# A change to a kernel

A Trainium2 kernel in raw Bass. Each change is traced through the code before it is run; then its result is given, and at the end why.

## The inputs

From the reference program:

~~~python
D_MODEL = 1024
BATCH = 1
SEQ = 512
DEPTH = 2
DEC_BATCH = 8
DEC_SEQ = 8
PAST_LEN = 4096
PAGE_SIZE = 128
N_A_LAYERS = (DEPTH + 1) // 2
N_C_LAYERS = DEPTH // 2
POOL_WINDOWS = (2, 4, 8, 16)
POOL_GROUPS = len(POOL_WINDOWS)
POOL_WIDTH = D_MODEL // 2
POOL_GW = POOL_WIDTH // POOL_GROUPS
POOL_BUF = max(POOL_WINDOWS) - 1
MLSTM_HEADS = 4
MLSTM_WIDTH = D_MODEL // 2
MLSTM_HD = MLSTM_WIDTH // MLSTM_HEADS
MLSTM_CHUNK = 64
CONV_W = 4
MIX_A = POOL_WIDTH + MLSTM_WIDTH
IN_A = 2 * POOL_WIDTH + 5 * MLSTM_WIDTH + 2 * MLSTM_HEADS
NSA_HEADS = 16
NSA_HD = D_MODEL // NSA_HEADS
NSA_KV = 4
NSA_REP = NSA_HEADS // NSA_KV
NSA_WIDTH = NSA_HEADS * NSA_HD
KVW = NSA_KV * NSA_HD
IN_C = NSA_WIDTH + 6 * KVW + 3 * NSA_HEADS + NSA_WIDTH
CMP_STRIDE = 16
CMP_BLOCK = 2 * CMP_STRIDE
SEL_BLOCK = 64
SEL_TOP = 16
WINDOW = 512
ROPE_THETA = 500000.0
ROPE_DIM = NSA_HD // 4
Q_BLOCK = 16
NEG = -1e30
FORCE = 1e4
EPS = 1e-6
kernel_name = "hybrid_pool_mlstm_nsa_decode_step"
~~~

The reference program's inputs, by name, type and shape:

~~~text
x_prompt: float32 [1, 512, 1024]
x_sample: float32 [8, 8, 1024]
c_prompt: float32 [1, 1024]
c_sample: float32 [8, 1024]
state_pool: float32 [1, 8, 15, 512]
state_conv: float32 [1, 8, 3, 1024]
state_C: float32 [1, 8, 4, 128, 128]
state_n: float32 [1, 8, 4, 128]
state_m: float32 [1, 8, 4]
cache_cmp_k: float32 [1, 320, 128, 4, 64]
cache_cmp_v: float32 [1, 320, 128, 4, 64]
cache_sel_k: float32 [1, 320, 128, 4, 64]
cache_sel_v: float32 [1, 320, 128, 4, 64]
cache_win_k: float32 [1, 8, 512, 4, 64]
cache_win_v: float32 [1, 8, 512, 4, 64]
page_table: int32 [8, 32]
a_norm: float32 [1, 1024]
a_ada_w: float32 [1, 1024, 3072]
a_ada_b: float32 [1, 3072]
a_w_in: float32 [1, 1024, 3592]
a_b_if: float32 [1, 8]
a_pool_w: float32 [1, 4, 128, 128]
a_pool_scale: float32 [1, 512]
a_conv_w: float32 [1, 4, 1024]
a_conv_b: float32 [1, 1024]
a_head_norm: float32 [1, 512]
a_w_out: float32 [1, 1024, 1024]
c_norm: float32 [1, 1024]
c_ada_w: float32 [1, 1024, 3072]
c_ada_b: float32 [1, 3072]
c_w_in: float32 [1, 1024, 3632]
c_b_gate: float32 [1, 48]
c_cmp_k_pos: float32 [1, 32]
c_cmp_k_w1: float32 [1, 64, 64]
c_cmp_k_b1: float32 [1, 64]
c_cmp_k_w2: float32 [1, 64, 64]
c_cmp_v_pos: float32 [1, 32]
c_cmp_v_w1: float32 [1, 64, 64]
c_cmp_v_b1: float32 [1, 64]
c_cmp_v_w2: float32 [1, 64, 64]
c_w_out: float32 [1, 1024, 1024]
final_norm: float32 [1024]
~~~

## The kernel

This version passes the check below. Parts that the changes do not touch are left out, as marked.

~~~python
from contextlib import ExitStack
import numpy as np
import concourse.bass as bass
from concourse import mybir
F32 = mybir.dt.float32
I32 = mybir.dt.int32
ALU = mybir.AluOpType
ACT = mybir.ActivationFunctionType
AX = mybir.AxisListType
P = 128
D = 1024
KT = D // P
TP = 512
NB = 8
TS = 8
NS = NB * TS
NT = TP + NS
# ... lines 18 to 20 left out
HD = 128
# ... lines 22 to 26 left out
PAST = PAGES * P
# ... lines 28 to 36 left out
PS = 15 + TS
CL = 3 + TP
CS = 3 + TS
# ... lines 40 to 42 left out
def const_array():
    parts, at = [], 0
# ... lines 45 to 54 left out
    put("block_keep", ((s[:, None] // TS == s[None, :] // TS) & (s[:, None] <= s[None, :])).astype(float))
    put("batch_rows", (s[:, None] // TS == np.arange(NB)[None, :]).astype(float))
# ... lines 57 to 59 left out
    seg[TP::TS] = 0
# ... lines 61 to 64 left out
    half = DH // 8
# ... lines 66 to 74 left out
    tok = np.concatenate([np.arange(TP), PAST + np.tile(np.arange(TS), NB)])
# ... lines 76 to 88 left out
    put("row_token", np.stack([(s[:, None] == b * TS + rows_t[None, :]) for b in range(NB)], 1).reshape(NS, -1).astype(float))
# ... lines 90 to 96 left out
    new = np.stack([np.where((s[None, :] // TS == b) & (s[None, :] % TS <= rows_t[:, None]), 0.0, NEG)
# ... lines 98 to 124 left out
    parts, at = [], 0
# ... lines 126 to 164 left out
def weight_chunks(v):
# ... lines 166 to 172 left out
    kc, vc, ks, vs, kw, vw = (kv_columns(c, 1024 + 256 * n) for n in range(6))
    cols += [kc, vc, ks, kw, vs, vw, head_pairs(c[:, 0:1024]), head_pairs(c[:, 1024 + 1536 + 48:])]
# ... lines 175 to 188 left out
        self.at = {n: i + 1 for i, n in enumerate(self.names)}
# ... lines 190 to 199 left out
def build(nc, v):
    with ExitStack() as ctx:
        def sbuf(name, cols, dt=F32, parts=P):
            return ctx.enter_context(nc.sbuf_tensor(name, [parts, cols], dt))
        def sem(name):
            return ctx.enter_context(nc.semaphore(name))
# ... lines 206 to 213 left out
        ps = ctx.enter_context(nc.psum_tensor("ps", [P, 8, 512], F32))
        ident, ones, eps = fixed[:, 0:P], fixed[:, P:2 * P], fixed[:, 2 * P:2 * P + 1]
# ... lines 216 to 219 left out
        modC = mods[:, 216:432].rearrange("p (k b) -> p k b", b=9)
# ... lines 221 to 247 left out
        proj_done, proj_evac = sem("proj_done"), sem("proj_evac")
        ada_main, ada_parts = sem("ada_main"), sem("ada_parts")
        w_extra = sem("w_extra")
        w_ready = [sem(f"w_ready{i}") for i in range(RING)]
# ... lines 252 to 262 left out
        def project(pe, name, plan, moving, narrow, between=None, ready=None, each_step=None, halves_apart=None):
            seen = set()
            parts_at = [None]
            def add_parts():
# ... lines 267 to 271 left out
                for ct in range(4):
                    last = pe.matmul(out[:, 9 * ct:9 * ct + 9], adap[:, ct * P:ct * P + P], ada_sum, start=True, stop=True)
                last.then_inc(proj_done, 1)
            parts = 0
            for i, (chunk, kind, index) in enumerate(plan):
# ... lines 277 to 302 left out
                if kind == "F":
                    ct = index % 4
# ... lines 305 to 308 left out
                    for k, half, out in steps:
                        if each_step is not None:
                            each_step(i, k, half)
                        last = pe.matmul(out[:, 0:HT], w[:, k, ct * P:ct * P + P], moving[k][:, half * HT:half * HT + HT],
# ... lines 313 to 342 left out
        in_small, in_x, in_n, in_consts = sem("in_small"), sem("in_x"), sem("in_n"), sem("in_consts")
        in_first = sem("in_first")
# ... lines 345 to 374 left out
        class Norm:
            def __init__(self, name, mod, norm, h, sq, std, am):
                self.mod, self.norm, self.h, self.sq, self.std, self.am = mod, norm, h, sq, std, am
                self.squared, self.added = sem(name + "_squared"), sem(name + "_added")
                self.summed, self.rooted = sem(name + "_summed"), sem(name + "_rooted")
                self.scaled, self.h_prompt, self.h_sample = sem(name + "_scaled"), sem(name + "_hp"), sem(name + "_hs")
# ... lines 381 to 398 left out
        def norm_dve(dve, n, mod_evac=0):
# ... lines 400 to 411 left out
            for k in range(0, KT, 2):
                dve.tensor_tensor(n.h[:, k:k + 2], xT[:, k:k + 2], n.std.unsqueeze(1).to_broadcast([P, 2, NT]), ALU.mult).then_inc(n.scaled, 1)
            if mod_evac:
                dve.wait_ge(proj_evac, mod_evac)
            dve.scalar_tensor_tensor(out=n.am, in0=n.mod[:, 8:16, :], scalar=1.0,
                                     in1=n.norm.unsqueeze(2).to_broadcast([P, KT, 9]), op0=ALU.add, op1=ALU.mult).then_inc(n.scaled, 1)
            dve.drain()
            hs = n.h[:, :, TP:NT].rearrange("p k (b t) -> p k b t", b=NB)
            dve.tensor_tensor(hs, hs, n.am[:, :, 1:9].unsqueeze(3).to_broadcast([P, KT, NB, TS]), ALU.mult)
            dve.drain()
            dve.tensor_tensor(hs, hs, n.mod[:, 0:8, 1:9].unsqueeze(3).to_broadcast([P, KT, NB, TS]),
                              ALU.add).then_inc(n.h_sample, 1)
        nA = Norm("normA", modA, sm("a_norm"), hT, qk_, std, amod)
        csil_zero, csilu_done = sem("csil_zero"), sem("csilu_done")
        pads_done, conv_done, conv_free = sem("pads_done"), sem("conv_done"), sem("conv_free")
        pool_mm, gate_done = sem("pool_mm"), sem("gate_done")
        pool_in, pool_out, out_staged, outs = sem("pool_in"), sem("pool_out"), sem("out_staged"), sem("outs")
# ... lines 429 to 432 left out
        with nc.Block() as block:
# ... lines 434 to 486 left out
            def _(act):
# ... lines 488 to 499 left out
                def evac_ada(i, index, mod, bias):
# ... lines 501 to 504 left out
                    act.activation(adap, main, ACT.Copy).then_inc(ada_parts, 1)
                    act.wait_ge(proj_done, u0 + i + 1)
                    for ct in range(4):
                        k = 4 * index + ct
                        last = act.activation(mod[:, k, :], samp[:, 9 * ct:9 * ct + 9], ACT.Identity, bias=bias[:, k:k + 1])
# ... lines 510 to 517 left out
                for i, (chunk, kind, index) in enumerate(plan_a):
                    if i < 4:
                        continue
                    if kind == "A":
                        ours = chunk in W_ADA_A
                        evac_ada(i, index, modA if ours else modC, sm("a_ada_b" if ours else "c_ada_b"))
# ... lines 524 to 528 left out
                    if chunk in (W_QK, W_QK + 1):
                        act.activation(qkE[:, index, 3:3 + HT], main[:, 0:HT], ACT.Copy)
                        act.activation(qkE[:, index, 3 + HT:CL], samp[:, 0:TP - HT], ACT.Copy)
                        last = act.activation(qkE[:, index, CL:].rearrange("p (b j) -> p b j", b=NB)[:, :, 3:CS], s8, ACT.Copy)
                    elif chunk == W_POOL:
                        act.activation(xpE[:, index, 15:15 + HT], main[:, 0:HT], ACT.Copy)
                        act.activation(xpE[:, index, 15 + HT:PL], samp[:, 0:TP - HT], ACT.Copy)
                        last = act.activation(xpE[:, index, PL:].rearrange("p (b j) -> p b j", b=NB)[:, :, 15:PS], s8, ACT.Copy)
# ... lines 537 to 539 left out
                    elif chunk == W_V:
                        m = P if index < 4 else NS
                        last = act.activation(va[0:m, index, :, 0:HD], main[0:m, :].rearrange("p (h e) -> p h e", h=H), ACT.Copy)
# ... lines 543 to 557 left out
            def _(dve):
# ... lines 559 to 569 left out
                def conv(i):
# ... lines 571 to 575 left out
                    xs = qkE[:, i, CL:].rearrange("p (b j) -> p b j", b=NB)
# ... lines 577 to 579 left out
                    dve.tensor_scalar(ys, xs[:, :, 0:TS], cw[:, i, 0:1], cb[:, i:i + 1], ALU.mult, ALU.add)
                    for j in range(1, 4):
# ... lines 582 to 584 left out
                        last = dve.scalar_tensor_tensor(out=ys, in0=xs[:, :, j:j + TS], scalar=cw[:, i, j:j + 1],
# ... lines 586 to 632 left out
                dve.tensor_copy(cstage[:, :, 1:9, :], qkE[:, :, CL:].rearrange("p k (b j) -> p k b j", b=NB)[:, :, :, TS:CS]).then_inc(out_staged, 1)
                dve.tensor_copy(pstage[:, :, 0, :], xpE[:, :, TP:PL])
                dve.tensor_copy(pstage[:, :, 1:9, :], xpE[:, :, PL:].rearrange("p k (b j) -> p k b j", b=NB)[:, :, :, TS:PS]).then_inc(out_staged, 1)
# ... lines 636 to 660 left out
        KS = HD ** -0.5
        in_c, zeroed = sem("in_c"), sem("zeroed")
        win_out = sem("win_out")
        pe_m, act_m, dve_m = sem("pe_mlstm"), sem("act_mlstm"), sem("dve_mlstm")
        hs4 = range(H)
        PE = Order(["stats"] + [("kt", h) for h in hs4] + [n for h in hs4 for n in
                   [("bc", h)] + [("s", h, i) for i in range(5)] + [("pv", h, i) for i in range(5)] + [("cp", h)]
                   + [("cs", h, i) for i in range(3)]] + [("ht", h) for h in hs4])
# ... lines 669 to 679 left out
        with nc.Block() as block:
# ... lines 681 to 701 left out
            def _(pe):
                pe.wait_ge(act_m, AC["rows"])
                pe.wait_ge(dve_m, DV["rows"])
                for t in range(4):
                    pe.transpose(ps[:, 0, t * P:t * P + P], stat_in[:, t * P:t * P + P], ident)
                pe.transpose(ps[0:NS, 1, 0:P], stat_in[:, TP:NT], ident).then_inc(pe_m, PE.one("stats"))
                for h in hs4:
                    if h:
                        pe.wait_ge(dve_m, DV[("wgk", h - 1)])
                    for t in range(4):
                        pe.transpose(ps[:, 6, t * P:t * P + P], qk[:, 4 + h, t * P:t * P + P], ident)
                    pe.transpose(ps[0:NS, 7, 0:P], qk[:, 4 + h, TP:NT], ident).then_inc(pe_m, PE.one(("kt", h)))
                for h in hs4:
# ... lines 715 to 718 left out
                    pe.matmul(ps[:, 1, P:P + NB], head_rows[:, h, :], wi[:, TS - 1:NS:TS], start=True, stop=True)\
# ... lines 720 to 760 left out
                for h in hs4:
                    for t in range(4):
                        pe.transpose(ps[:, 2 * h, t * P:t * P + P], hm[:, t, h, :], ident)
                    pe.transpose(ps[:, 2 * h + 1, 0:NS], hm[0:NS, 4, h, :], ident[0:NS, 0:NS]).then_inc(pe_m, PE.one(("ht", h)))
            @block.scalar
            def _(act):
# ... lines 767 to 774 left out
                for h in hs4:
# ... lines 776 to 780 left out
                    for tt in range(5):
                        m = P if tt < 4 else NS
                        act.wait_ge(pe_m, PE[("pv", h, tt)])
                        act.activation(hm[0:m, tt, h, :], ps[0:m, 4 + tt % 2, 0:HD], ACT.Copy)
                        act.activation(den[0:m, tt * H + h:tt * H + h + 1], ps[0:m, 4 + tt % 2, HD:HD + 1], ACT.Copy)\
                            .then_inc(act_m, AC.one(("hm", h, tt)))
                    act.wait_ge(pe_m, PE[("cp", h)])
                    act.activation(cst[:, h, :], ps[:, 6, 0:129], ACT.Copy).then_inc(act_m, AC.one(("cp", h)))
# ... lines 789 to 791 left out
            def _(dve):
# ... lines 793 to 808 left out
                dve.tensor_tensor(t0[:, TP:NT:TS], t0[:, TP:NT:TS], m0, ALU.max)
# ... lines 810 to 814 left out
                m_last = Mrow[:, TP + TS - 1:NT:TS].unsqueeze(2).to_broadcast([H, NB, TS])
                dve.tensor_scalar(stat_in[64:64 + H, 0:TP], r[:, 0:TP], Mrow[:, TP - 1:TP], None, ALU.subtract)
                dve.tensor_tensor(stat_in[64:64 + H, TP:NT].rearrange(by_b, b=NB), r[:, TP:NT].rearrange(by_b, b=NB), m_last, ALU.subtract)
                dve.tensor_tensor(wi.rearrange(by_b, b=NB), m0.unsqueeze(2).to_broadcast([H, NB, TS]),
# ... lines 819 to 821 left out
                dve.tensor_copy(mst[:, 1:9], t1[:, TP + TS - 1:NT:TS]).then_inc(dve_m, DV.one("rows"))
# ... lines 823 to 826 left out
                for h in hs4:
                    dve.wait_ge(pe_m, PE[("kt", h)])
                    for t in range(4):
                        dve.tensor_scalar(wgk[:, t, h, :], ps[:, 6, t * P:t * P + P], stats[:, t, 64 + h:65 + h], KS, ALU.mult, ALU.mult)
                    dve.tensor_scalar(wgk[0:NS, 4, h, :], ps[0:NS, 7, 0:P], stats[0:NS, 4, 64 + h:65 + h], KS, ALU.mult, ALU.mult)\
# ... lines 832 to 840 left out
                def weights(h, st):
# ... lines 842 to 850 left out
                    dve.scalar_tensor_tensor(out=PTm[0:m, pt_at[st]:pt_at[st] + n], in0=ps[0:m, 2 + st % 2, 0:n], scalar=KS,
                                             in1=e[:, 0:n], op0=ALU.mult, op1=ALU.mult).then_inc(dve_m, DV.one(("p", h, st)))
                for h in hs4:
# ... lines 854 to 860 left out
                    dq = bass.AP(qz.tensor, qz.offset, [qz.ap[0], [NS + TS, NB], [1, TS]])
# ... lines 862 to 866 left out
                    dve.tensor_tensor(wgkz[0:NS], wgk[0:NS, 4, h, :].unsqueeze(1).to_broadcast([NS, NB, HD]),
                                      ca("batch_rows", NS).unsqueeze(2).to_broadcast([NS, NB, HD]), ALU.mult)\
# ... lines 869 to 890 left out
                dve.tensor_tensor(hm3, hm3, den.unsqueeze(2).to_broadcast([P, 5 * H, HD]), ALU.mult)
# ... lines 892 to 899 left out
                dve.tensor_tensor(hm3, hm3, ssq.unsqueeze(2).to_broadcast([P, 5 * H, HD]), ALU.mult).then_inc(dve_m, DV.one("hm"))
# ... lines 901 to 907 left out
        def residual(dve, name, mod, count, after=None):
            for i in range(count):
# ... lines 910 to 916 left out
                dve.tensor_tensor(s8, s8, mod[:, 16 + i, 1:9].unsqueeze(2).to_broadcast([P, NB, TS]), ALU.mult)
# ... lines 918 to 926 left out
        zT = take(KT * NT).rearrange("p (k n) -> p k n", k=KT)
# ... lines 928 to 978 left out
        nC = Norm("normC", modC, sm("c_norm"), hC, None, stdC, amC)
# ... lines 980 to 1011 left out
        in_d, swapped, roped, set_up = sem("in_d"), sem("swapped"), sem("roped"), sem("set_up")
        gate_sum, gate_sig, qblk_done = sem("gate_sum"), sem("gate_sig"), sem("qblk_done")
# ... lines 1014 to 1016 left out
        with nc.Block() as block:
# ... lines 1018 to 1058 left out
            def _(act):
# ... lines 1060 to 1066 left out
                for i, (chunk, kind, index) in enumerate(plan_c):
# ... lines 1068 to 1070 left out
                    if chunk in (W_CC, W_VV):
                        out = vv[:, index, :] if chunk == W_VV else (ccz[:, index, :] if index < 4 else cczs)
                        last = act.activation(out[0:m, :], main[0:m, :], ACT.Copy)
                    elif chunk is None:
                        last = act.activation(gates[0:m, index, :], main[0:m, 0:48], ACT.Copy)
                    else:
                        z = chunk in (W_ZC, W_ZC + 1)
                        out = kk[:, index, :] if chunk == W_KK else (zT if z else qT)[:, index, :]
                        f = ACT.Silu if z else ACT.Copy
# ... lines 1080 to 1085 left out
            def _(dve):
                dve.scalar_tensor_tensor(out=nC.am, in0=nC.mod[:, 8:16, :], scalar=1.0,
                                         in1=nC.norm.unsqueeze(2).to_broadcast([P, KT, 9]), op0=ALU.add, op1=ALU.mult)
                dve.wait_ge(nC.rooted, 3)
                for lo, hi in ((0, P), (P, 2 * P), (TP, NT), (2 * P, 3 * P), (3 * P, TP)):
                    dve.reciprocal(stdC[:, lo:hi], stdC[:, lo:hi])
                    dve.drain()
                    last = dve.tensor_tensor(nC.h[:, :, lo:hi], xT[:, :, lo:hi], stdC[:, lo:hi].unsqueeze(1).to_broadcast([P, KT, hi - lo]),
# ... lines 1094 to 1099 left out
                    dve.tensor_tensor(hs, hs, nC.am[:, :, 1:9].unsqueeze(3).to_broadcast([P, KT, NB, TS]), ALU.mult)
                    dve.drain()
                    dve.tensor_tensor(hs, hs, nC.mod[:, 0:8, 1:9].unsqueeze(3).to_broadcast([P, KT, NB, TS]),
# ... lines 1103 to 1105 left out
                for x, name in enumerate("kv"):
# ... lines 1107 to 1112 left out
                    for g in range(2):
                        rows = slice(g * DH, g * DH + DH)
                        dve.tensor_copy(w1b[rows, x, rows], sm("w1" + name)[rows, :])
                        dve.tensor_copy(w2b[rows, x, rows], sm("w2" + name)[rows, :])
                for g in range(2):
                    rows, o = slice(g * DH, g * DH + DH), g * DH
# ... lines 1119 to 1134 left out
                for gp in range(2):
                    for g2 in range(2):
                        for r in range(R):
                            row = (2 * gp + g2) * 32 + r
                            rows = slice(g2 * DH, g2 * DH + DH)
                            dve.tensor_copy(qblk[rows, gp, :, row:row + 4 * TS - 3:4],
                                            qT[rows, gp * 4 + r, TP:NT].rearrange("p (b t) -> p b t", b=NB))
                dve.wait_ge(proj_evac, u0c + len(plan_c))
                dve.tensor_tensor(gates, gates, sm("b_gate").unsqueeze(1).to_broadcast([P, 5, 48]), ALU.add).then_inc(gate_sum, 1)
# ... lines 1144 to 1162 left out
        def compress_dve_keys(dve, kcT, n, bank, bank2):
            cos = cd("cmp_cos")[:, 0:n].unsqueeze(1).to_broadcast([P, 2, n])
            sin = cd("cmp_sin")[:, 0:n].unsqueeze(1).to_broadcast([P, 2, n])
# ... lines 1166 to 1171 left out
        pe_p, act_p, dve_p = sem("pe_pcmp"), sem("act_pcmp"), sem("dve_pcmp")
# ... lines 1173 to 1175 left out
        with nc.Block() as block:
            @block.tensor
            def _(pe):
# ... lines 1179 to 1192 left out
                for gp in range(2):
                    for g2 in range(2):
                        rows = slice(g2 * DH, g2 * DH + DH)
# ... lines 1196 to 1199 left out
            def _(act):
# ... lines 1201 to 1205 left out
                act.activation(vcP, ps[0:2 * NC_P, 5, 0:P], ACT.Copy).then_inc(act_p, AC2.one("vcs"))
            @block.vector
            def _(dve):
# ... lines 1209 to 1220 left out
                dve.tensor_tensor(g3, ps[:, 2, 0:NB * 48].rearrange("p (b c) -> p b c", b=NB),
                                  cc_("row_head").unsqueeze(1).to_broadcast([P, NB, 48]), ALU.mult)
# ... lines 1223 to 1235 left out
        negm, sums, rs = (take_ring(8).rearrange("p (s h) -> p s h", s=4) for _ in range(3))
# ... lines 1237 to 1252 left out
        in_pm = sem("in_prompt_masks")
        pe_a, act_a, dve_a = sem("pe_attn"), sem("act_attn"), sem("dve_attn")
# ... lines 1255 to 1287 left out
        CR = 4
        SLOT = GP * 512
        pe_c, act_c, dve_c = sem("pe_cmp"), sem("act_cmp"), sem("dve_cmp")
        cring_slots = [spare[:, 0:SLOT], spare[:, SLOT:2 * SLOT], ccz_, constC[:, 0:SLOT]]
        cring = [slot.rearrange("p (q c) -> p q c", q=GP) for slot in cring_slots]
        c_in = [[sem(f"c_in_{eng}{s}") for s in range(CR)] for eng in ("sp", "pool")]
# ... lines 1294 to 1326 left out
        def load_cmp(eng, half, pair):
            ids = page_ids(eng, 1, (2 * pair + half) * GP)
            for d in range(2):
                q = 2 * pair + d
                if q >= CR:
                    eng.wait_ge(pe_c, PC_["pool", (q - CR) // NG, (q - CR) % NG])
                for j in range(2):
                    eng.dma_start(cring[q % CR][:, 2 * half + j, :], v["cmp_pages"][bass.ds(ids[2 * d + j], 1)]
                                  .rearrange("o p c -> (o p) c")).then_inc(c_in[half][q % CR], 16)
        def prompt_cmp_scores(pe, gp):
            for r in range(R):
                for t in range(4):
                    for g2 in range(2):
                        rows, o = slice(g2 * DH, g2 * DH + DH), (r * 4 + t) * NC_P
# ... lines 1341 to 1343 left out
        def prompt_scores(pe, i):
# ... lines 1345 to 1352 left out
            for g2 in range(2):
                rows = slice(g2 * DH, g2 * DH + DH)
# ... lines 1355 to 1357 left out
        def prompt_turn(pe, i):
# ... lines 1359 to 1361 left out
            if t is None:
# ... lines 1363 to 1365 left out
                for t in range(4):
                    m = ((u % 4) * 4 + t) * 2
                    last = pe.transpose(ps[0:2 * NC_P, TB, t * P:t * P + P],
                                        pc[:, u // 4, m:m + 2, :].rearrange("p h n -> p (h n)"), ident)
# ... lines 1370 to 1372 left out
            for h in range(2):
                if i >= 1 + h:
                    pe.wait_ge(act_a, AC3[("e", i - 1, h)] if h in heads_of(i - 1) else AC3[("e", i - 2, h)])
                for n in range(t + 1):
                    last = pe.transpose(ps[:, TB + h, n * P:n * P + P], Pb[:, tile_no[i] % 4, h, n * P:n * P + P], ident)
                last.then_inc(pe_a, PE3.one(("t", i, h)))
        def prompt_values(pe, i):
            u, t, br = steps[i]
            pe.wait_ge(act_a, AC3[("e", i, heads_of(i)[-1])])
            if t is None:
                if u:
                    pe.wait_ge(dve_a, DV3[("o", u - 1)])
                for g2 in range(2):
                    rows = slice(g2 * NC_P, g2 * NC_P + NC_P)
# ... lines 1387 to 1402 left out
        def prompt_turned(act, i):
            u, t, br = steps[i]
            if t is None:
                act.wait_ge(pe_a, PE3[("t", i, 0)])
                act.activation(pcT[0:2 * NC_P, u % 2, :], ps[0:2 * NC_P, TB, :], ACT.Copy).then_inc(act_a, AC3.one(("e", i, 0)))
                return
            s = (t + 1) * P
            for h in range(2):
# ... lines 1411 to 1413 left out
                act.activation(PTb[:, tile_no[i] % 3, h, 0:s], ps[:, TB + h, 0:s], ACT.Copy).then_inc(act_a, AC3.one(("e", i, h)))
# ... lines 1415 to 1433 left out
        def prompt_cmp_mask(dve, gp):
            dve.wait_ge(pe_a, PE3["sc%d" % gp])
            add = pcmp_add.rearrange("p (t n) -> p t n", t=4).unsqueeze(1).to_broadcast([P, R, 4, NC_P])
# ... lines 1437 to 1440 left out
        def prompt_cmp_max(dve, gp):
# ... lines 1442 to 1446 left out
            dve.tensor_tensor(pc[:, gp], pc[:, gp], pcs[:, gp, :].unsqueeze(2).to_broadcast([P, 32, NC_P]), ALU.subtract)\
                .then_inc(dve_a, DV3.one("cm%d" % gp))
        def prompt_cmp_probs(dve, gp):
# ... lines 1450 to 1460 left out
            dve.tensor_tensor(pc[:, gp], pc[:, gp], pcs[:, gp, :].unsqueeze(2).to_broadcast([P, 32, NC_P]), ALU.mult)\
                .then_inc(dve_a, DV3.one("cp%d" % gp))
        def prompt_gate(dve, u):
            last_step = max(i for i in ends_unit if ends_unit[i] == u)
            dve.wait_ge(pe_a, PE3[("pv", last_step)])
            dve.tensor_tensor(zT[:, u, 0:TP], ps[:, OB, :], zT[:, u, 0:TP], ALU.mult).then_inc(dve_a, DV3.one(("o", u)))
        def pe_pool(pe, n, g):
            half, q = g // 4, g % 4
            at = n * NG + g
            for h in range(2):
                pe.wait_ge(c_in[h][at % CR], 32 * (at // CR + 1))
# ... lines 1472 to 1475 left out
            page = cring[at % CR]
# ... lines 1477 to 1489 left out
        def pe_rows_turn(pe, n, half):
# ... lines 1491 to 1493 left out
            for c in range(4):
                last = pe.transpose(ps[:, XB, c * P:c * P + P], rows_[:, half, c * P:c * P + P], ident)
# ... lines 1496 to 1512 left out
        def pe_scores_c(pe, n):
            pe.wait_ge(dve_c, DC_["kcb", n])
            pe.wait_ge(act_c, AC_["vcs", n])
            for gp in range(2):
                rows = slice(gp * DH, gp * DH + DH)
                last = pe.matmul(ps[rows, XB, 0:NCMP], qblk[:, gp, n, rows], kcT[:, gp, 0:NCMP], start=True, stop=True)
            last.then_inc(pe_c, PC_.one(("sc", n)))
        def pe_probs_c(pe, n):
# ... lines 1521 to 1523 left out
            pe.transpose(ps[:, XB, 256:256 + P], Pc[:, 0:P], ident)
            pe.transpose(ps[0:NCMP - P, XB, 256 + P:256 + 2 * P], Pc[:, P:NCMP], ident).then_inc(pe_c, PC_.one(("pt", n)))
# ... lines 1526 to 1573 left out
        def act_rows(act, n, half):
# ... lines 1575 to 1577 left out
            act.activation(rows_[:, half, :], ps[:, half, :], ACT.Copy).then_inc(act_c, AC_.one(("rows", n, half)))
        def act_values_c(act, n):
            act.wait_ge(pe_c, PC_["vc", n])
            act.activation(vcs[:, 0, :], ps[:, XB, 0:KVW], ACT.Copy)
            act.activation(vcs[0:NCMP - P, 1, :], ps[0:NCMP - P, XB, KVW:2 * KVW], ACT.Copy).then_inc(act_c, AC_.one(("vcs", n)))
# ... lines 1583 to 1588 left out
        def act_probs_c(act, n):
            act.wait_ge(pe_c, PC_["pt", n])
            act.activation(PcT[:, 0, :], ps[:, XB, 256:256 + P], ACT.Copy)
            act.activation(PcT[0:NCMP - P, 1, :], ps[0:NCMP - P, XB, 256 + P:256 + 2 * P], ACT.Copy).then_inc(act_c, AC_.one(("pt", n)))
# ... lines 1593 to 1612 left out
        def dve_keys(dve, n, swapped_weights):
            x = ps[:, XB, 0:2 * NCMP].rearrange("p (c n) -> p c n", c=2)
            turn = cd("cmp_sin" if swapped_weights else "cmp_cos").unsqueeze(1).to_broadcast([P, 2, NCMP])
# ... lines 1616 to 1648 left out
            dve.match_replace(score2, best, score, -1.0)
            dve.drain()
            dve.max(best2, score2)
            dve.drain()
            dve.match_replace(score, best2, score2, -1.0)
            dve.drain()
            dve.tensor_scalar(drop_all[:, n, :], score, 0.0, NEG, ALU.is_ge, ALU.mult).then_inc(dve_c, DC_.one(("sel", n)))
            dve.drain()
        def dve_fill(dve, n, s, slot):
            old, new, at = n >= 1, n < NB, (s, slot)
            if at == (1, "b") and old:
                dve_keys(dve, n - 1, False)
            if at == (2, "b") and old:
                dve_keys(dve, n - 1, True)
            if at == (4, "b") and old:
                dve_max_c(dve, n - 1)
            if at == (5, "a") and old:
                dve_probs_c(dve, n - 1)
            if at == (5, "b") and new:
                dve_pooled(dve, n, 0)
            if at == (7, "a") and old:
                dve_out_c(dve, n - 1)
            if at == (7, "b") and old:
                dve_select(dve, n - 1)
            if at == (8, "a") and new:
                dve_pooled(dve, n, 1)
        KR, KS = 8, 16
        NL = NG + 1
        SS = qk_c[:, 0:PAST + NS + TP + NS]
        SNEW, SWIN, SWNEW = PAST, PAST + NS, PAST + NS + TP
        HALF = SLOT // 2
        qk_free = qk_c[:, PAST + TP + 2 * NS:PAST + TP + 2 * NS + SLOT]
        def halves(areas):
            return [area[:, h * HALF:h * HALF + HALF] for area in areas for h in range(2)]
        ring_halves = halves([wring_[:, s * SLOT:(s + 1) * SLOT] for s in range(6)])
        k_homes = halves([cring_slots[0], cring_slots[1]]) + ring_halves[0:4]
        v_homes = halves([cring_slots[2], cring_slots[3]]) + ring_halves[4:8] + halves([vv_[:, 0:SLOT], qk_free]) + ring_halves[8:12]
        PTr = ph_[:, 0:3 * TP].rearrange("p (s n) -> p s n", s=3)
        top[0] = mark_end
        o_row, mxs, negmax, sums_, rsum = take(DH), take(11), take(2), take(22), take(2)
        sums11 = sums_.rearrange("p (b c) -> p b c", b=2)
# ... lines 1690 to 1696 stand in the diff
        JS = list(range(NG)) + [NG + 1, NG]
        NJ = len(JS)
        LAST = NJ - 1
        scored, kept, maxed = sem("sel_scored"), sem("sel_kept"), sem("sel_maxed")
        exped, turned, copied = sem("sel_exped"), sem("sel_turned"), sem("sel_copied")
        valued, combined = sem("sel_valued"), sem("sel_combined")
        tile_in, tile_done, tile_added = sem("out_tile_in"), sem("out_tile_done"), sem("out_tile_added")
        so_turned, so_gated = sem("so_turned"), sem("so_gated")
        def keys_home(n, i):
            return k_homes[(n * NL + i) % KR]
        def values_home(n, i):
            return v_homes[(n * NL + i) % KS]
        def wait_home(eng, n, i):
            at = n * NL + i
            if at < CR:
                eng.wait_ge(pe_c, PC_["pool", NB - 1, CR + 2 + at // 2])
            elif at < KR:
                eng.wait_ge(pe_a, PE3["pv", U - 1])
            else:
                eng.wait_ge(scored, (at - KR) // NL * NJ + (at - KR) % NL + 1)
            if KS - CR <= at < KS:
                eng.wait_ge(dve_c, DC_["sel", NB - 1])
            if at >= KS:
                n0, i0 = (at - KS) // NL, (at - KS) % NL
                eng.wait_ge(valued, n0 * NJ + JS.index(i0) + 1)
        def bring(eng, n, i, half, lo, cols, src):
            k, vals, done = keys_home(n, i)[:, lo:lo + cols], values_home(n, i)[:, lo:lo + cols], kv_in[half][(n * NL + i) % KS]
            if vals.offset > k.offset:
                both = bass.AP(k.tensor, k.offset, [list(k.ap[0]), [vals.offset - k.offset, 2], [1, cols]])
                eng.dma_start(both, src.rearrange("p (x c) -> p x c", x=2)).then_inc(done, 16)
            else:
                eng.dma_start(k, src[:, 0:cols]).then_inc(done, 16)
                eng.dma_start(vals, src[:, cols:2 * cols]).then_inc(done, 16)
        def load_kv(eng, half, n, pair):
            ids = page_ids(eng, 0, ((n * (NG // 2) + pair) * 2 + half) * GP)
            for d in range(2):
                i = 2 * pair + d
                wait_home(eng, n, i)
                for j in range(2):
                    bring(eng, n, i, half, (2 * half + j) * KVW, KVW,
                          v["kv_pages"][bass.ds(ids[2 * d + j], 1)].rearrange("o p c -> (o p) c"))
# ... lines 1738 to 1740 left out
        def pe_scores(pe, n, i):
            if i <= NG:
                pe.wait_ge(kv_in[0][(n * NL + i) % KS], kv_total[0, n, i])
                if i < NG:
                    pe.wait_ge(kv_in[1][(n * NL + i) % KS], kv_total[1, n, i])
# ... lines 1746 to 1764 left out
        def pe_turn(pe, n, at):
# ... lines 1766 to 1770 left out
            if j == NG + 1:
                pe.transpose(bank[0:NS, 0:P], SS[:, SNEW:SNEW + NS], ident)
                last = pe.transpose(bank[0:NS, P:2 * P], SS[:, SWNEW:SWNEW + NS], ident)
            else:
                o = j * TP if j < NG else SWIN
                for q in range(4):
                    last = pe.transpose(bank[:, q * P:q * P + P], SS[:, o + q * P:o + q * P + P], ident)
            last.then_inc(turned, 1)
        def pe_values(pe, n, at):
# ... lines 1780 to 1784 left out
            def add(x, m, at_row, values, start, stop):
                for g in range(G):
                    rows, o = slice(32 * g, 32 * g + 32), at_row + 32 * g
# ... lines 1788 to 1798 left out
        def act_exp(act, n, at):
# ... lines 1800 to 1806 left out
            for o, w, which, c, sign in parts:
                last = act.activation(SS[:, o:o + w], SS[:, o:o + w], ACT.Exp, scale=sign, bias=negmax[:, which:which + 1],
                                      accum_out=sums11[:, n % 2, c:c + 1])
            last.then_inc(exped, 1)
        def act_turned(act, n, at):
# ... lines 1812 to 1814 left out
            if JS[at] == NG + 1:
                last = act.activation(PTr[0:NS, at % 3, 0:2 * P], ps[0:NS, 4 + at % 2, 0:2 * P], ACT.Copy)
            else:
                last = act.activation(PTr[:, at % 3, :], ps[:, 4 + at % 2, :], ACT.Copy)
            last.then_inc(copied, 1)
        new3 = cd("new_add").rearrange("p (b s) -> p b s", b=NB)
        def dve_scores(dve, n, i):
# ... lines 1822 to 1825 left out
            if i < NG:
                keep = drop_all[:, n, 8 * i:8 * i + 8].unsqueeze(2).to_broadcast([P, 8, 64])
                dve.tensor_tensor_reduce(SS[:, i * TP:i * TP + TP].rearrange("p (k n) -> p k n", k=8), bank.rearrange("p (k n) -> p k n", k=8),
                                         keep, -1.0, 3.0e38, ALU.add, ALU.min, mxs[:, i:i + 1]).then_inc(kept, 1)
            elif i == NG:
                dve.tensor_tensor_reduce(SS[:, SWIN:SWIN + TP], bank, cd("win_add"), -1.0, 3.0e38, ALU.add, ALU.min,
                                         mxs[:, NG + 1:NG + 2]).then_inc(kept, 1)
            else:
                dve.scalar_tensor_tensor(out=SS[:, SNEW:SNEW + NS], in0=bank[:, 0:NS], scalar=drop_all[:, n, NSEL - 1:NSEL],
                                         in1=new3[:, n, :], op0=ALU.add, op1=ALU.add)
                dve.tensor_tensor(SS[:, SWNEW:SWNEW + NS], bank[:, NS:2 * NS], new3[:, n, :], ALU.add).then_inc(kept, 1)
                dve.drain()
                dve.tensor_reduce(mxs[:, NG:NG + 1], SS[:, SNEW:SNEW + NS], AX.X, ALU.max, negate=True)
                dve.tensor_reduce(mxs[:, NG + 2:NG + 3], SS[:, SWNEW:SWNEW + NS], AX.X, ALU.max, negate=True)
                dve.drain()
                if n:
                    dve.wait_ge(exped, n * NJ)
                dve.tensor_reduce(negmax[:, 0:1], mxs[:, 0:NG + 1], AX.X, ALU.min)
                dve.tensor_reduce(negmax[:, 1:2], mxs[:, NG + 1:NG + 3], AX.X, ALU.min).then_inc(maxed, 1)
        def dve_combine(dve, n):
            dve.wait_ge(valued, n * NJ + NJ)
            if n >= 2:
                dve.wait_ge(so_turned, n - 1)
            dve.tensor_reduce(rsum[:, 0:1], sums11[:, n % 2, 0:NG + 1], AX.X, ALU.add)
            dve.tensor_reduce(rsum[:, 1:2], sums11[:, n % 2, NG + 1:NG + 3], AX.X, ALU.add)
            dve.tensor_scalar(o_row, oc_all[:, n, :], grow[:, n, 0:1], None, ALU.mult)
            dve.drain()
            dve.tensor_scalar(rsum, rsum, 1e-30, None, ALU.max)
            dve.drain()
            dve.reciprocal(rsum, rsum)
            dve.drain()
            dve.tensor_tensor(rsum, rsum, grow[:, n, 1:3], ALU.mult)
            for x in range(2):
                dve.drain()
                dve.scalar_tensor_tensor(out=o_row, in0=ps[:, OB, x * DH:x * DH + DH], scalar=rsum[:, x:x + 1],
                                         in1=o_row, op0=ALU.mult, op1=ALU.add)
            dve.drain()
            for x in range(2):
                last = dve.tensor_scalar(oS[:, n % 2, x * DH:x * DH + DH], o_row, 1.0, None, ALU.mult)
            last.then_inc(combined, 1)
            dve.drain()
        f_acc, f_sq = kcT_[:, 0:TP], kcT_[:, TP:2 * TP]
        f_std = w12_[:, 0:NT]
        xs = xT[:, :, TP:NT]
        f_sqs = SS[:, 0:KT * NS].rearrange("p (k n) -> p k n", k=KT)
        last_w = [keys_home(NB - 1, 1 + ct).rearrange("p (k c) -> p k c", k=KT) for ct in range(KT)]
        last_in = [sem(f"last_tiles_in{i}") for i in range(4)]
# ... lines 1873 to 1878 stand in the diff
                pe.wait_ge(dve_a, DV3["o", 7])
            else:
                pe.wait_ge(tile_added, n)
            for k in range(KT):
                last = pe.matmul(ps[:, 0, :], tile_w[:, k, :], zT[:, k, 0:TP], start=(k == 0), stop=(k == KT - 1))
            last.then_inc(tile_done, 1)
        def pe_out_turn(pe, n):
            pe.wait_ge(combined, n + 1)
            if n:
                pe.wait_ge(so_gated, n)
            pe.transpose(ps[:, 1, 0:P], oS[:, n % 2, :], ident).then_inc(so_turned, 1)
        def dve_out_gate(dve, n):
            dve.wait_ge(so_turned, n + 1)
            for g2 in range(2):
                rows = slice(g2 * DH, g2 * DH + DH)
                got = ps[rows, 1, 0:P].rearrange("p (c h t r) -> p c h r t", c=2, h=2, t=TS)[:, :, g2]
                z = zT[rows, :, TP + n * TS:TP + n * TS + TS].rearrange("p (c r) t -> p c r t", c=2)
                last = dve.tensor_tensor(z, got, z, ALU.mult)
            last.then_inc(so_gated, 1)
        def dve_out_tile(dve, n):
            dve.wait_ge(tile_done, n + 1)
            dve.scalar_tensor_tensor(out=xT[:, n, 0:TP], in0=ps[:, 0, :], scalar=modC[:, 16 + n, 0:1], in1=xT[:, n, 0:TP],
                                     op0=ALU.mult, op1=ALU.add).then_inc(tile_added, 1)
        def dve_square(dve, n):
            dve.drain()
            dve.tensor_tensor(f_sq if n else f_acc, xT[:, n, 0:TP], xT[:, n, 0:TP], ALU.mult).then_inc(f_squares, 1)
            if n:
                dve.drain()
                dve.tensor_tensor(f_acc, f_acc, f_sq, ALU.add).then_inc(f_squares, 1)
        with nc.Block() as block:
            @block.sync
            def _(sp):
                sp.dma_start(pmask, v["prompt_masks"]).then_inc(in_pm, 16)
                for pair in range(NB * NG // 2):
                    load_cmp(sp, 0, pair)
                for n in range(NB):
                    for pair in range(NG // 2):
                        load_kv(sp, 0, n, pair)
                        if pair == 1:
                            sp.wait_ge(*((tile_done, n) if n else (pe_c, PC_["turn", NB - 1, 1])))
                            sp.dma_start(lohi_[:, 0:1024], v["out_tiles"][n]).then_inc(tile_in, 16)
                    load_window(sp, n)
                for i in range(4):
                    sp.wait_ge(scored, (NB - 1) * NJ + 2 * i + 3)
                    for h in range(2):
                        sp.dma_start(keys_home(NB - 1, 1 + 2 * i + h), v["out_tiles"][2 * i + h]).then_inc(last_in[i], 16)
# ... lines 1925 to 1929 left out
                store(sp, y[:, :, TP:NT], xT[:, :, TP:NT])
                sp.wait_ge(outs, n_outs[0])
            @block.gpsimd
            def _(pool):
                for pair in range(NB * NG // 2):
                    load_cmp(pool, 1, pair)
                for n in range(NB):
                    for pair in range(NG // 2):
                        load_kv(pool, 1, n, pair)
                pool.wait_ge(win_out, 32 * NB)
            @block.tensor
            def _(pe):
                prompt_cmp_scores(pe, 0)
                prompt_cmp_scores(pe, 1)
                for i in range(U + SU):
                    if i < U and is_tile[i]:
                        prompt_scores(pe, i)
                    pe_fill(pe, i // SU, i % SU, "a")
                    if 2 <= i < U + 2:
                        prompt_turn(pe, i - 2)
                    pe_fill(pe, i // SU, i % SU, "b")
                    if 3 <= i < U + 3:
                        prompt_values(pe, i - 3)
                    pe_fill(pe, i // SU, i % SU, "c")
                for i in range(NJ):
                    pe_scores(pe, 0, i)
                for n in range(NB):
                    pe_out_tile(pe, n)
                    if n:
                        pe_out_turn(pe, n - 1)
                    for at in range(NJ + 1):
                        if at <= LAST:
                            pe_turn(pe, n, at)
                        if at >= 1:
                            pe_values(pe, n, at - 1)
                        if n < NB - 1 and at >= 2:
                            pe_scores(pe, n + 1, at - 2)
                        if n == NB - 1 and at == 5:
                            pe.wait_ge(f_squares, 2 * KT - 1)
                            pe.wait_ge(tile_added, KT)
                            pe.matmul(ps[:, 0, :], ones, f_acc, start=True, stop=True).then_inc(f_summed, 1)
# ... lines 1971 to 1988 stand in the diff
            def _(act):
                def cmp_exp(gp):
                    act.wait_ge(dve_a, DV3["cm%d" % gp])
                    act.activation(pc[:, gp], pc[:, gp], ACT.Exp).then_inc(act_a, AC3.one("cexp%d" % gp))
                cmp_exp(0)
                for i in range(U + SU):
                    act_fill(act, i // SU, i % SU, "first")
                    if 2 <= i < U + 2:
                        prompt_turned(act, i - 2)
                    act_fill(act, i // SU, i % SU, "a")
                    if i < U and is_tile[i]:
                        prompt_exp(act, i)
                    act_fill(act, i // SU, i % SU, "b")
                    if i == 5:
                        cmp_exp(1)
                for n in range(NB):
                    act_exp(act, n, 0)
                    for at in range(NJ):
                        if at < LAST:
                            act_exp(act, n, at + 1)
# ... lines 2009 to 2014 stand in the diff
            def _(dve):
                dve.wait_ge(in_pm, 16)
                prompt_cmp_mask(dve, 0)
                prompt_cmp_mask(dve, 1)
                prompt_cmp_max(dve, 0)
                prompt_cmp_probs(dve, 0)
                for i in range(U + SU):
                    if i - 4 in ends_unit:
                        prompt_gate(dve, ends_unit[i - 4])
                    if i < U and is_tile[i]:
                        prompt_max(dve, i)
                    dve_fill(dve, i // SU, i % SU, "a")
                    if 1 <= i <= U and is_tile[i - 1]:
                        prompt_normalise(dve, i - 1)
                    dve_fill(dve, i // SU, i % SU, "b")
                    if i == 3:
                        prompt_cmp_max(dve, 1)
                    if i == 6:
                        prompt_cmp_probs(dve, 1)
                for i in range(NJ):
                    dve_scores(dve, 0, i)
                for n in range(NB):
                    if n:
                        dve_combine(dve, n - 1)
                    dve_out_tile(dve, n)
                    if n:
                        dve_out_gate(dve, n - 1)
                    for i in range(NJ):
                        if n < NB - 1:
                            dve_scores(dve, n + 1, i)
                        if i == 3:
                            dve_square(dve, n)
                dve_combine(dve, NB - 1)
                dve_out_gate(dve, NB - 1)
                dve.wait_ge(f_rooted, 1)
                dve.reciprocal(f_std[:, 0:TP], f_std[:, 0:TP])
                dve.drain()
                for k in range(KT):
                    last = dve.scalar_tensor_tensor(out=xT[:, k, 0:TP], in0=xT[:, k, 0:TP], scalar=sm("final_norm")[:, k:k + 1],
# ... lines 2054 to 2068 stand in the diff
                dve.wait_ge(s_rooted, 1)
                dve.reciprocal(f_std[:, TP:NT], f_std[:, TP:NT])
                dve.drain()
                dve.tensor_tensor(xs, xs, f_std[:, TP:NT].unsqueeze(1).to_broadcast([P, KT, NS]), ALU.mult).then_inc(s_out, 1)
def feature_pages(a):
    n, t = a.shape[:2]
    return a.reshape(n, t, 2, 2, DH).transpose(0, 3, 4, 2, 1).reshape(n, P, 2 * t)
def by_queue(pages):
    return pages.reshape(NB, PAGES // 8, 2, 2, 2).transpose(0, 1, 3, 2, 4).reshape(1, -1)
def cmp_pages(v):
    return np.concatenate([v[f"cache_cmp_{x}"][0].reshape(-1, P, KVW) for x in "kv"], axis=2)
def kernel(**inputs):
    import concourse.bacc as bacc
    from concourse.bass_utils import run_bass_kernel_spmd
    v = {k: np.ascontiguousarray(np.asarray(a)) for k, a in inputs.items()}
    const = const_array()
    cut = CONST["tok_cos"][0]
    tokens = np.concatenate([v["x_prompt"][0], v["x_sample"].reshape(NS, D)], axis=0)
    arrays = {
        "small": small_array(v),
        "fixed": np.concatenate([np.eye(P), np.ones((P, P)), np.full((P, 1), EPS),
                                 np.arange(P)[:, None] % 32 == np.arange(1 + NB)[None, :]], axis=1).astype(np.float32),
        "constA": const[:, :cut],
        "constC": const[:, cut:CONST["second part"]],
        "constD": const[:, CONST["second part"]:CONST["third part"]],
        "pool_masks": const[:, CONST["third part"]:CONST["fourth part"]],
        "prompt_masks": const[:, CONST["fourth part"]:],
        "x": tokens.T.reshape(KT, P, NT).transpose(1, 0, 2).reshape(P, -1),
        "narrow": narrow_weights(v).reshape(P, -1),
        "pool_w": v["a_pool_w"][0].transpose(1, 0, 2).reshape(P, -1),
        "weights": weight_chunks(v),
        "out_tiles": out_tiles(v),
        "page_table": np.concatenate([by_queue(v["page_table"]),
                                      by_queue(v["page_table"].reshape(NB, 2, 4, 4).transpose(0, 1, 3, 2))], axis=0),
        "cmp_pages": cmp_pages(v),
        "kv_pages": np.concatenate([feature_pages(v["cache_sel_k"][0]), v["cache_sel_v"][0].reshape(-1, P, KVW)], axis=2),
        "win_kv": np.concatenate([feature_pages(v["cache_win_k"][0]),
                                  v["cache_win_v"][0].reshape(NB, 4, P, KVW).transpose(0, 2, 1, 3).reshape(NB, P, 4 * KVW)],
                                 axis=2),
        "state_C": v["state_C"][0].transpose(2, 0, 1, 3).reshape(P, NB * H, HD),
    }
# ... lines 2110 to 2128 left out
    res = [y[None, :TP], y[TP:].reshape(NB, TS, D), pool_p, pool_s, conv_p, conv_s,
           o["C_p"].transpose(1, 0, 2)[None, None], o["C_s"].reshape(P, NB, H, HD).transpose(1, 2, 0, 3)[None],
           n[:, :H].T[None, None], n[:, H:].reshape(P, NB, H).transpose(1, 2, 0)[None], m[:, 0][None, None], m[:, 1:].T[None]]
    def tokens_of(part, lo):
        p = o[part + "_p"][:, :, lo:lo + KVW].transpose(1, 0, 2).reshape(1, 1, TP, G, DH)
        return [p, o[part + "_s"][:, lo:lo + KVW].reshape(1, NB, TS, G, DH)]
    def keys(t):
        k = o["kk"][:, t:t + 2].reshape(2, DH, 2, NT).transpose(3, 2, 0, 1).reshape(NT, G, DH)
        return [k[None, None, :TP], k[TP:].reshape(1, NB, TS, G, DH)]
# ... lines 2138 to 2140 left out
    for new, old in ((keys(2), wk), (tokens_of("vv", KVW), wv)):
        res += [new[0], np.concatenate([old[:, :, TS:], new[1]], axis=2)]
    return tuple(np.ascontiguousarray(a) for a in res)
~~~

## The check

Each version is built for the chip and then run in the instruction-level simulator with its race detector on. The run must end, and the outputs must be finite and agree with the reference within bounds. A version can fail by a data race, a semaphore race, a deadlock, NaN or inf, wrong values, a read of memory that it has not written, or a refusal by the build. The simulator fills memory that was never written with NaN and refuses most reads of bytes that still belong to an earlier tile.

## Change 1, to the kernel above

~~~diff
--- before.py
+++ after.py
@@ -1690,7 +1690,7 @@
         kv_in = [[sem(f"kv_in_{eng}{s}") for s in range(KS)] for eng in ("sp", "pool")]
         kv_total, kv_count = {}, [[0] * KS, [0] * KS]
         for at in range(NB * NL):
-            pieces = 2 if v_homes[at % KS].offset < k_homes[at % KR].offset and (at // CR) % 2 == 0 else 1
+            pieces = 1 if v_homes[at % KS].offset > k_homes[at % KR].offset else 2
             for h in range(2):
                 kv_count[h][at % KS] += 16 * pieces * (2 if at % NL < NG else 1 - h)
                 kv_total[h, at // NL, at % NL] = kv_count[h][at % KS]
@@ -1873,6 +1873,8 @@
         f_squares, f_summed, f_rooted = sem("f_squares"), sem("f_summed"), sem("f_rooted")
         s_done, s_squares, s_summed, s_rooted = sem("s_done"), sem("s_squares"), sem("s_summed"), sem("s_rooted")
         f_out, s_out = sem("f_out"), sem("s_out")
+        s_rows, s_copied = sem("s_rows"), sem("s_copied")
+        s_tok = SS[:, KT * NS:KT * NS + TP]
         def pe_out_tile(pe, n):
             pe.wait_ge(tile_in, 16 * (n + 1))
             if n == 0:
@@ -1971,18 +1973,22 @@
                     if n < NB - 1:
                         pe_scores(pe, n + 1, LAST)
                 pe_out_turn(pe, NB - 1)
-                for ct in range(KT):
-                    pe.wait_ge(last_in[ct // 2], 32)
-                    if ct == 0:
-                        pe.wait_ge(so_gated, NB)
-                    out = ps[:, 2 + ct // 4, ct % 4 * NS:ct % 4 * NS + NS]
+                for i in range(4):
+                    pe.wait_ge(last_in[i], 32)
+                pe.wait_ge(so_gated, NB)
+                for ct in range(4):
                     for k in range(KT):
-                        last = pe.matmul(out, last_w[ct][:, k, :], zT[:, k, TP:NT], start=(k == 0), stop=(k == KT - 1))
-                    if ct % 4 == 3:
-                        last.then_inc(s_done, 1)
+                        for half in range(2):
+                            last = pe.matmul(ps[half * NS:half * NS + NS, 2 + half, ct * P:ct * P + P], zT[:, k, TP:NT],
+                                             last_w[4 * half + ct][:, k, :], start=(k == 0), stop=(k == KT - 1))
+                last.then_inc(s_rows, 1)
+                pe.wait_ge(s_copied, 1)
+                for ct in range(4):
+                    last = pe.transpose(ps[:, 5, ct * P:ct * P + P], s_tok[:, ct * P:ct * P + P], ident)
+                last.then_inc(s_done, 1)
                 for k in range(KT):
-                    if k % 4 == 0:
-                        pe.wait_ge(s_squares, k // 4 + 1)
+                    if k == 0:
+                        pe.wait_ge(s_squares, 1)
                     last = pe.matmul(ps[:, 4, 0:NS], ones, f_sqs[:, k, :], start=(k == 0), stop=(k == KT - 1))
                 last.then_inc(s_summed, 1)
             @block.scalar
@@ -2009,6 +2015,11 @@
                         act_turned(act, n, at)
                 act.wait_ge(f_summed, 1)
                 act.activation(f_std[:, 0:TP], ps[:, 0, :], ACT.Sqrt, scale=1.0 / D, bias=eps[:, 0:1]).then_inc(f_rooted, 1)
+                act.wait_ge(s_rows, 1)
+                for half in range(2):
+                    rows = slice(half * NS, half * NS + NS)
+                    last = act.activation(s_tok[rows, :], ps[rows, 2 + half, :], ACT.Copy)
+                last.then_inc(s_copied, 1)
                 act.wait_ge(s_summed, 1)
                 act.activation(f_std[:, TP:NT], ps[:, 4, 0:NS], ACT.Sqrt, scale=1.0 / D, bias=eps[:, 0:1]).then_inc(s_rooted, 1)
             @block.vector
@@ -2054,15 +2065,16 @@
                                                     in1=f_std[:, 0:TP], op0=ALU.mult, op1=ALU.mult)
                     if k % 4 == 3:
                         last.then_inc(f_out, 1)
+                dve.wait_ge(s_done, 1)
+                halves_of = ps[:, 5, :].rearrange("p (c h n) -> p h c n", c=4, h=2)
                 for h in range(2):
-                    ks = slice(4 * h, 4 * h + 4)
-                    dve.wait_ge(s_done, h + 1)
-                    got = ps[:, 2 + h, 0:4 * NS].rearrange("p (k b t) -> p k b t", k=4, b=NB)
+                    got = halves_of[:, h].rearrange("p c (b t) -> p c b t", b=NB)
                     dve.tensor_tensor(got, got, modC[:, 16 + 4 * h:20 + 4 * h, 1:9].unsqueeze(3).to_broadcast([P, 4, NB, TS]), ALU.mult)
-                    dve.drain()
-                    dve.tensor_tensor(xs[:, ks], xs[:, ks], ps[:, 2 + h, 0:4 * NS].rearrange("p (k n) -> p k n", k=4), ALU.add)
-                    dve.drain()
-                    dve.tensor_tensor(f_sqs[:, ks], xs[:, ks], xs[:, ks], ALU.mult).then_inc(s_squares, 1)
+                dve.drain()
+                for h in range(2):
+                    dve.tensor_tensor(xs[:, 4 * h:4 * h + 4], xs[:, 4 * h:4 * h + 4], halves_of[:, h], ALU.add)
+                dve.drain()
+                dve.tensor_tensor(f_sqs, xs, xs, ALU.mult).then_inc(s_squares, 1)
                 dve.drain()
                 for k in range(KT):
                     dve.tensor_scalar(xs[:, k], xs[:, k], sm("final_norm")[:, k:k + 1], None, ALU.mult)
~~~

### Trace

1. Inventory of the diff.
   - `pieces`: the rule for counting DMAs per home, which feeds `kv_total`.
   - New semaphores `s_rows` and `s_copied`. New view `s_tok = SS[:, 512:1024]`, since KT*NS = 8*64 = 512 and TP = 512.
   - PE tail: all four `last_in` waits come first, and the operands of the sample out-projection are swapped. Outputs go to banks 2 and 3, then `s_rows`, a wait on `s_copied`, four transposes into bank 5, and `s_done` once. `s_squares` is waited on once.
   - ACT tail: two copies from banks 2 and 3 to `s_tok`, between the `f_rooted` and `s_rooted` activations.
   - DVE tail: one `s_done` wait, a view `halves_of` of bank 5, two multiplies, two adds, one square.

2. `pieces`. `bring` issues one DMA when `vals.offset > k.offset` and two otherwise. Both offsets shift by the same `lo`, so the new expression is exactly that test. Could it differ from the old one? They differ only where v lies below k and `(at // CR) % 2` is 1, that is at % 8 in 4..7. There k homes are ring halves 0..3 and v homes are ring halves 4..7 (at%16 4..7) or 8..11 (at%16 12..15), which lie above in the same `wring_`. Both rules give 1. For at % 8 in 0..3 the two rules agree except for equal offsets, and separate homes have none. The totals do not change.

3. Weight arrival. SP puts `out_tiles[2*i+h]` into `keys_home(7, 1+2*i+h)`, two DMAs of 16 on `last_in[i]`. PE waits for 32 on each, the full total, so no partial count can meet it. Home numbers are 64..71, mod 8 = 0..7, which are distinct. SP's waits are `scored` >= 73, 75, 77, 79. The last `pe_scores(pe, 7, LAST)` is issued before this tail and brings it to 80. Waiting for all four at once therefore closes no cycle.

4. Matmul shapes. The stationary operand is `zT[:, k, TP:NT]`, 128 x 64. The moving operand is `last_w[4*half+ct][:, k, :]`, 128 x 128. The result is 64 tokens by 128 features, the transpose of the removed form. Half 0 writes partitions 0-63 of bank 2; half 1 writes 64-127 of bank 3. The start partition 64 is a legal column tile, and `pe_scores_c` already writes `ps[rows, XB, ...]` with a full-K operand.

5. Do the interleaved groups clear each other? For ct=0, k=0 the two starts fall in different banks. For ct=1 a start in bank 2 clears bits over quadrants 0 and 1 of that bank, but the ct=0 group ended at k=7 and its data is kept. Each next matmul of ct=1 finds the bits of its own columns 128..255 set. ct=3 fills columns 384..511. The Trainium skill's PSUM page describes a clear of bits only, so this is sound.

6. Earlier users of banks 2, 3 and 5. The PE tail waits for `so_gated` >= 8, and DVE increments that last after `dve_combine(7)`, behind all its `dve_scores` instructions. DVE is therefore past any score bank. Bank 5 is read by `act_turned` at odd `at`. The last is at=9 for n=7, and it precedes the new copies in ACT's stream. PE transposes into bank 5 only after `s_copied`. The TensorE page says matmuls complete in program order and that ACT is strict FIFO, so each increment on a last instruction covers those before it.

7. `s_tok` bytes. SS columns 512..1023 held chunk j=1 of the scores. For n=7, DVE writes them, ACT exponentiates in place, and PE transposes them in `pe_turn(pe, 7, 1)`. ACT's new writes wait for `s_rows`, on a PE matmul behind that transpose. Does another live buffer share them? `f_sqs` is SS columns 0..511. `qk_free` begins at PAST+TP+2*NS = 4096+512+128 = 4736. `f_acc` is in `kcT_`, `f_std` in `w12_`. The tile weights are in `spare` and `wring_`. No overlap is visible; the `take` definitions of `qk_c` and `spare` are left out.

8. Copies. ACT waits for `s_rows` 1. With half=0 it copies partitions 0-63 of bank 2, all 512 columns; with half=1 partitions 64-127 of bank 3. Together they write all 128 partitions of `s_tok`, so the transposes meet no unwritten element. Input and output start at the same partition. PE is stalled on `s_copied`, and DVE reads neither bank, so no bank collision arises.

9. Transposes. Column ct*128 + half*64 + token of bank 5 holds that token's feature from tile 4*half+ct. `"p (c h n) -> p h c n"` with c=4, h=2, n=64 picks offset c*128 + h*64 + n. Samples: h=0,c=0 is tile 0; h=1,c=0 at column 64 is tile 4; h=1,c=3 at column 448 is tile 7. `modC[:, 16+4*h:20+4*h]` and `xs[:, 4*h:4*h+4]` name the same tiles. The split of n into b, t is 8 x 8, matching the removed `(k b t)` order.

10. DVE legality and hazards. Each instruction has at most one PSUM input, fp32, and the multiply writes fp32 back to its own place. The two multiplies touch disjoint columns. Then come a drain, two adds on disjoint tiles of `xs`, a drain, a square of all of `xs`, and a drain before the `final_norm` scaling. Removed with the loop were two `s_done` waits and per-half drains; one wait now covers all of bank 5 because PE makes the increment on its last transpose.

11. Second reduction. DVE writes all eight tiles of `f_sqs` before `s_squares` 1, and PE waits for it at k=0. Bank 4's last ACT reader was at=8, already passed. PE's transposes read `s_tok` while DVE writes only columns 0..511.

12. Deadlock pass. DVE: combine 7, gate 7, `f_rooted`, scaling, `s_done`. ACT: `f_summed`, then `f_rooted`, then `s_rows`, `s_copied`, `s_summed`. PE: `so_gated` 8, `s_rows`, `s_copied`, `s_done`, `s_squares`, `s_summed`. `f_summed` needs `f_squares` 15 and `tile_added` 8, given in the n=7 trip. Every wait looks back, and no cycle appears.

13. Resources. Two more semaphores are held for the whole kernel. The complete count cannot be formed from the printed lines; the large printed families are 32 for `kv_in` and 8 for `c_in`, with 256 in hardware. The lines that store y are partly left out, and `f_out` and `s_out` keep their increments.

14. Weighing. No fault was found. The riskiest new access is ACT's write into `s_tok` over old score columns, closed by `act.wait_ge(s_rows, 1)` behind PE's last transpose of them. Next is the tile order in bank 5, which the index arithmetic of step 9 confirms. The forecast is that the version passes; what risk remains lies in unseen allocation lines and the semaphore total.

Verdict before the run: it passes the check (chance of passing: 90 in 100).

### Result

The version passed the check. It also gave the right result on a Trainium2 chip.

## Why change 1 passed

A near version failed with a data race:

~~~text
PsumBankConflict: PSUM bank conflict (core 0): PE WRITE(ps) and the earlier PE WRITE(ps) both use PSUM bank 5, partitions 0-31, and nothing orders them: the earlier instruction is PE instruction #5032 and engine PE is only synchronized with PE instructions through #5028. PSUM collision: two Tensor Engine matmuls from different row tiles (stationary operands at SBUF partitions 0 and 64, tiling mode 64x128) write the same PSUM bank quadrant (partitions 0-127 and 0-127) without ordering. The PE array runs different row tiles of one tiling mode concurrently; on trn2 this is NRT error 1004 (PSUM_COLLISION) at 4 or more fp32 columns per matmul and silently wrong sums at 1-2 columns.
[cut]
~~~

From that version to this one:

~~~diff
--- before.py
+++ after.py
@@ -1984,7 +1984,6 @@
                 last.then_inc(s_rows, 1)
                 pe.wait_ge(s_copied, 1)
-                for ct in range(KT):
-                    rows = slice(ct // 4 * NS, ct // 4 * NS + NS)
-                    last = pe.transpose(ps[:, 5, ct * NS:ct * NS + NS], s_tok[rows, ct % 4 * P:ct % 4 * P + P], ident[rows, rows])
+                for ct in range(4):
+                    last = pe.transpose(ps[:, 5, ct * P:ct * P + P], s_tok[:, ct * P:ct * P + P], ident)
                 last.then_inc(s_done, 1)
                 for k in range(KT):
@@ -2068,8 +2067,11 @@
                         last.then_inc(f_out, 1)
                 dve.wait_ge(s_done, 1)
-                got = ps[:, 5, :].rearrange("p (k b t) -> p k b t", k=KT, b=NB)
-                dve.tensor_tensor(got, got, modC[:, 16:24, 1:9].unsqueeze(3).to_broadcast([P, KT, NB, TS]), ALU.mult)
-                dve.drain()
-                dve.tensor_tensor(xs, xs, ps[:, 5, :].rearrange("p (k n) -> p k n", k=KT), ALU.add)
+                halves_of = ps[:, 5, :].rearrange("p (c h n) -> p h c n", c=4, h=2)
+                for h in range(2):
+                    got = halves_of[:, h].rearrange("p c (b t) -> p c b t", b=NB)
+                    dve.tensor_tensor(got, got, modC[:, 16 + 4 * h:20 + 4 * h, 1:9].unsqueeze(3).to_broadcast([P, 4, NB, TS]), ALU.mult)
+                dve.drain()
+                for h in range(2):
+                    dve.tensor_tensor(xs[:, 4 * h:4 * h + 4], xs[:, 4 * h:4 * h + 4], halves_of[:, h], ALU.add)
                 dve.drain()
                 dve.tensor_tensor(f_sqs, xs, xs, ALU.mult).then_inc(s_squares, 1)
~~~

The place where this could most easily break is the turn of `s_tok` into bank 5. The samples' rows sit in two halves of partitions, 0-63 and 64-127. The near version turned each half alone: `s_tok[rows, ...]` with `ident[rows, rows]`, `rows` starting at 0 for `ct` 0..3 and at 64 for 4..7. Those are 64-row stationary operands in two row tiles, and all eight transposes write bank 5 on all 128 partitions with no wait between them. The message names start partitions 0 and 64 and mode 64x128. The pair is likely `ct` 3, as #5032, and `ct` 4.

The rule is stated by the message and by the Trainium skill's PSUM page: different row tiles of one tiling mode may not write one PSUM bank quadrant at the same time, and software must order them.

This version keeps it with `pe.transpose(ps[:, 5, ct * P:ct * P + P], s_tok[:, ct * P:ct * P + P], ident)`. Each operand spans all 128 rows, so there is only one row tile. Both halves land side by side in each 128-column group, and `"p (c h n) -> p h c n"` restores the tile order. The projection also contracts over 128 partitions; its two halves are different column tiles, in banks 2 and 3.

The trace in hindsight. The forecast was right, but the deciding rule was never tested. Step 4 looked at the column tile only, and step 9 checked bank 5's index order, which is correct, not the row tiles; the full 128-row operands are what keep that bank safe. One false statement: step 11, "PE's transposes read s_tok while DVE writes only columns 0..511". DVE's `f_sqs` write comes after `dve.wait_ge(s_done, 1)`, which the last transpose meets, so those reads are over. Recounted and sound: homes 64..71, `scored` waits 73, 75, 77, 79, total 80, `f_squares` 15, offset 4736. Steps 6, 7 and 13 leaned partly on left-out lines (score banks, allocations, semaphore total). The simulator pass and the right chip result settle those doubts for this version.

To carry over. When transposes or matmuls on slices of partitions write one PSUM bank quadrant, check where each stationary operand starts and how many rows it has: different row tiles of one tiling mode need an order or separate banks or quadrants, while full 128-row operands form one tile.
